# A change to a kernel

A Trainium2 kernel in raw Bass. Each change is traced through the code before it is run; then its result is given, and at the end why.

## The inputs

From the reference program:

~~~python
D_MODEL = 1024
BATCH = 1
SEQ = 512
DEPTH = 2
DEC_BATCH = 1
DEC_SEQ = 32
PAST_LEN = 256
CHUNK = 64
A_PAST_CHUNKS = 8
N_HEADS_A = 8
HEAD_DIM_A = 64
REL_MIN = -(CHUNK - 1)
REL_MAX = 2 * CHUNK
N_REL = REL_MAX - REL_MIN + 1
N_HEADS_B = 4
HEAD_K_B = 64
HEAD_V_B = 128
GATE_RANK = 16
GATE_NORM = 16.0
CONV_W = 31
D_FF = 4 * D_MODEL
N_AB_LAYERS = (DEPTH + 1) // 2
N_C_LAYERS = DEPTH // 2
EPS = 1e-6
WA = N_HEADS_A * HEAD_DIM_A
KB = N_HEADS_B * HEAD_K_B
VB = N_HEADS_B * HEAD_V_B
P_AB = 3 * WA + 2 * KB + 2 * VB + GATE_RANK
kernel_name = "chunk_band_gla_conformer_hybrid_step"
_drawn_inputs = setup_inputs
def setup_inputs(seed: int = 0) -> dict:
    key = jax.random.key(seed)
    ks = jax.random.split(key, 32)
    def nrm(k, shape, scale):
        return jax.random.normal(k, shape, jnp.float32) * scale
    la_len = min(A_PAST_CHUNKS * CHUNK, PAST_LEN)
    return {
        "x_prompt": nrm(ks[0], (BATCH, SEQ, D_MODEL), 1.0),
        "x_sample": nrm(ks[1], (DEC_BATCH, DEC_SEQ, D_MODEL), 1.0),
        "cache_a_k": nrm(ks[2], (N_AB_LAYERS, DEC_BATCH, la_len, N_HEADS_A, HEAD_DIM_A), 1.0),
        "cache_a_v": nrm(ks[3], (N_AB_LAYERS, DEC_BATCH, la_len, N_HEADS_A, HEAD_DIM_A), 1.0),
        "state_b": nrm(ks[4], (N_AB_LAYERS, DEC_BATCH, N_HEADS_B, HEAD_K_B, HEAD_V_B), 0.5),
        "cache_c": nrm(ks[5], (N_C_LAYERS, DEC_BATCH, CONV_W - 1, D_MODEL), 0.5),
        "norm_mix_g": 1.0 + nrm(ks[6], (DEPTH, D_MODEL), 0.02),
        "norm_ffn_g": 1.0 + nrm(ks[7], (DEPTH, D_MODEL), 0.02),
        "w_in_ab": nrm(ks[8], (N_AB_LAYERS, D_MODEL, P_AB), D_MODEL ** -0.5),
        "a_q_norm_g": 1.0 + nrm(ks[9], (N_AB_LAYERS, HEAD_DIM_A), 0.02),
        "a_k_norm_g": 1.0 + nrm(ks[10], (N_AB_LAYERS, HEAD_DIM_A), 0.02),
        "a_rel_bias": nrm(ks[11], (N_AB_LAYERS, N_HEADS_A, N_REL), 0.5),
        "b_gate_w_up": nrm(ks[12], (N_AB_LAYERS, GATE_RANK, KB), GATE_RANK ** -0.5),
        "b_gate_b": nrm(ks[13], (N_AB_LAYERS, KB), 0.1),
        "b_out_norm_g": 1.0 + nrm(ks[14], (N_AB_LAYERS, HEAD_V_B), 0.02),
        "w_out_ab": nrm(ks[15], (N_AB_LAYERS, D_MODEL, D_MODEL), D_MODEL ** -0.5),
        "c_w_pw1": nrm(ks[16], (N_C_LAYERS, D_MODEL, 2 * D_MODEL), D_MODEL ** -0.5),
        "c_b_pw1": nrm(ks[17], (N_C_LAYERS, 2 * D_MODEL), 0.02),
        "c_w_dw": nrm(ks[18], (N_C_LAYERS, CONV_W, D_MODEL), CONV_W ** -0.5),
        "c_b_dw": nrm(ks[19], (N_C_LAYERS, D_MODEL), 0.02),
        "c_ln_g": 1.0 + nrm(ks[20], (N_C_LAYERS, D_MODEL), 0.02),
        "c_ln_b": nrm(ks[21], (N_C_LAYERS, D_MODEL), 0.02),
        "c_w_pw2": nrm(ks[22], (N_C_LAYERS, D_MODEL, D_MODEL), D_MODEL ** -0.5),
        "c_b_pw2": nrm(ks[23], (N_C_LAYERS, D_MODEL), 0.02),
        "w_ffn_up": nrm(ks[24], (DEPTH, D_MODEL, D_FF), D_MODEL ** -0.5),
        "w_ffn_down": nrm(ks[25], (DEPTH, D_FF, D_MODEL), D_FF ** -0.5),
    }
def setup_inputs(seed=0):
    import zlib
    import numpy as np
    out = dict(_drawn_inputs(seed))
    spreads = {}
    factors = {'a_q_norm_g': 111.813,
     'b_out_norm_g': 16.531,
     'c_b_dw': 3.75,
     'c_ln_g': 141.157,
     'c_ln_b': 126.556,
     'c_b_pw2': 96.759,
     'norm_ffn_g': 5.043,
     'a_rel_bias': 4.889}
    for name, (base, spread) in spreads.items():
        noise = np.random.default_rng([zlib.crc32(name.encode()), seed]).standard_normal(out[name].shape)
        drawn = base * np.exp(spread * noise) if base else spread * noise
        out[name] = __import__('jax').numpy.asarray(drawn.astype(out[name].dtype))
    for name, factor in factors.items():
        out[name] = (out[name] * factor).astype(out[name].dtype)
    return out
~~~

## The kernel

This version passes the check below. Parts that the changes do not touch are left out, as marked.

~~~python
from contextlib import ExitStack
import concourse.bass as bass
from concourse import mybir
F32 = mybir.dt.float32
F32R = mybir.dt.float32r
ACT = mybir.ActivationFunctionType
ALU = mybir.AluOpType
AX = mybir.AxisListType
P = 128
D = 1024
KT = D // P
SEQ, DEC = 512, 32
TOK = SEQ + DEC
HALF = TOK // 2
TT = SEQ // P
# ... lines 16 to 18 left out
HB, DKB, DVB = 4, 64, 128
PAST = 256
# ... lines 21 to 24 left out
CW = SEQ + PAD + DEC + 2
PE_TAPS = 11
# ... lines 27 to 38 left out
T_Q, T_K, T_V, T_QB, T_KB, T_VB, T_GB = 0, 4, 8, 12, 14, 16, 20
N_PROJ = 24
def tile0(u):
    return 8 + 2 * u + (2 if u >= U_PW2 else 0)
def levels():
    return [64 >> n for n in range(7)]
def hybrid_kernel(nc, x_prompt, x_sample, cache_a_k, cache_a_v, state_b, cache_c, norm_mix_g, norm_ffn_g,
                  w_in_ab, a_q_norm_g, a_k_norm_g, a_rel_bias, b_gate_w_up, b_gate_b, b_out_norm_g, w_out_ab,
                  c_w_pw1, c_b_pw1, c_w_dw, c_b_dw, c_ln_g, c_ln_b, c_w_pw2, c_b_pw2, w_ffn_up, w_ffn_down,
                  y_prompt, y_sample, ak_prompt, av_prompt, ak_sample, av_sample, sb_prompt, sb_sample,
                  cc_prompt, cc_sample):
    ctx = ExitStack()
    def sb(stack, name, shape, dt=F32):
        return stack.enter_context(nc.sbuf_tensor(name, shape, dt))
    def sem(name):
        return ctx.enter_context(nc.semaphore(name))
    resid = sb(ctx, "resid", [P, KT, TOK])
    with ExitStack() as over:
        w_raw = sb(over, "w_raw", [P, 2, KT, 256])
    lq0 = sb(ctx, "lq0", [P, 2 * KT * 256])[:, 0:7 * TOK].rearrange("p (l b t) -> p l b t", l=7, b=2)
    with ExitStack() as over:
        w_h, w_l = [], []
        for n in range(2):
            w_h.append(sb(over, f"w_h{n}", [P, KT, 256], F32R))
            w_l.append(sb(over, f"w_l{n}", [P, KT, 256], F32R))
    lev = sb(ctx, "lev", [P, 2, 2 * KT * 256])[:, :, 0:7 * TOK].rearrange("p n (l t) -> p n l t", l=7)
    ident = sb(ctx, "ident", [P, P])
# ... lines 66 to 72 stand in the diff
    eps = sb(ctx, "eps", [P, 1])
    w_dw = sb(ctx, "w_dw", [P, KT, CONV])
    w_dw_h = sb(ctx, "w_dw_h", [P, KT, PE_TAPS], F32R)
    w_dw_l = sb(ctx, "w_dw_l", [P, KT, PE_TAPS])
    cc_T = sb(ctx, "cc_T", [P, KT, PAD])
    gate_w = sb(ctx, "gate_w", [RANK, HB * DKB])
    state = sb(ctx, "state", [P, 2, DVB])
    state_s = sb(ctx, "state_s", [P, 2, DVB])
    sq = sb(ctx, "sq", [P, 2, CW])
    sumsq = sb(ctx, "sumsq", [P, TOK])
    rstd = sb(ctx, "rstd", [P, CW])
    xn = sb(ctx, "xn", [P, 3, TOK])
    small = sb(ctx, "small", [P, 16])
    with ExitStack() as over:
        x_h = sb(over, "x_h", [P, KT, TOK], F32R)
        x_l = sb(over, "x_l", [P, KT, TOK], F32R)
        xf_h = sb(over, "xf_h", [P, KT, TOK], F32R)
        odd_h = sb(over, "odd_h", [P, KT, TOK], F32R)
        xf_l = sb(over, "xf_l", [P, KT, TOK], F32R)
        odd_l = sb(over, "odd_l", [P, KT, TOK], F32R)
        hid_h, hid_l = (x_h, odd_h), (x_l, odd_l)
        relu = sb(over, "relu", [P, 2, TOK])
        relu2 = sb(over, "relu2", [P, 2, TOK])
    with ExitStack() as over:
        v_rows = sb(over, "v_rows", [P, TT + 1, HA * DA])
        vb_rows = sb(over, "vb_rows", [P, TT + 1, HB * DVB])
        with ExitStack() as att:
            k_rows = sb(att, "k_rows", [P, TT + 1, HA * DA])
            ck_T = sb(att, "ck_T", [P, 4, PAST])
        kd = sb(over, "kd", [P, 2, TOK])
# ... lines 103 to 109 stand in the diff
        with ExitStack() as mix:
            x_rows = sb(mix, "x_rows", [P, TT + 1, D])
            dw_rows = sb(mix, "dw_rows", [CONV, D])
            cc_rows = sb(mix, "cc_rows", [PAD, D])
        with ExitStack() as mix:
            proj = sb(mix, "proj", [P, N_PROJ, TOK])
            lr = sb(mix, "lr", [RANK, TOK])
            with ExitStack() as part:
                qk_sq = sb(part, "qk_sq", [P, 8, TOK])
                wlr = sb(part, "wlr", [P, KT, RANK])
                wlr_h = sb(part, "wlr_h", [P, KT, P], F32R)
                wlr_l = sb(part, "wlr_l", [P, KT, P], F32R)
            with ExitStack() as part:
                ck_rows = sb(part, "ck_rows", [P, 2, HA * DA])
                cv_rows = sb(part, "cv_rows", [P, 2, HA * DA])
                bias = sb(part, "bias", [P, 2, 512])
                prob = sb(part, "prob", [P, 4, 512])
                prob_T = sb(part, "prob_T", [P, 2, 512])
                mean_row = sb(part, "mean_row", [P, 2 * P])
                pick_row = sb(part, "pick_row", [P, HB, P])
            with ExitStack() as part:
                lq1 = sb(part, "lq1", [P, 7, 2, TOK // 2])
                lone_q1 = sb(part, "lone_q1", [P, 2, TOK])
            rel = sb(mix, "rel", [HA, NREL])
# ... lines 134 to 144 left out
        y_rows = sb(over, "y_rows", [P, 2, TT + 1, P])
        y_fin = sb(over, "y_fin", [P, 2, TOK])
# ... lines 147 to 152 left out
    ps = ctx.enter_context(nc.psum_tensor("ps", [P, 8, 512], F32))
    rel_dram = nc.dram_tensor("rel_scratch", (HA, P, 640), F32, kind="Internal").ap()
# ... lines 155 to 162 left out
    def frames(c):
        return slice(c * P, c * P + (P if c < TT else DEC))
    def width(c):
        return P if c < TT else DEC
    x_landed = [sem(f"x_landed{c}") for c in range(TT + 1)]
    gains_landed, rows_landed = sem("gains_landed"), sem("rows_landed")
    late_landed = sem("late_landed")
    w_landed = [sem("w_landed0"), sem("w_landed1")]
    w_hi, w_lo = sem("w_hi"), sem("w_lo")
    consts = sem("consts")
    gains_T, gains_ready = sem("gains_T"), sem("gains_ready")
    r_ready = sem("r_ready")
    vec_T = sem("vec_T")
    vec_ready = sem("vec_ready")
    gemm_done = sem("gemm_done")
    slot_free = [sem("slot_free0"), sem("slot_free1")]
    sq_ready, sumsq_step, ms_ready, std_ready, rstd_ready = (sem(n) for n in (
        "sq_ready", "sumsq_step", "ms_ready", "std_ready", "rstd_ready"))
    xn_ready, xh_ready, xl_ready = sem("xn_ready"), sem("xh_ready"), sem("xl_ready")
    relu2_done, hidh_done, hidl_done = sem("relu2_done"), sem("hidh_done"), sem("hidl_done")
    wlr_hi, wlr_lo = sem("wlr_hi"), sem("wlr_lo")
    qk_sq_ready, qk_ms, qk_std, qk_norm = (sem(n) for n in ("qk_sq_ready", "qk_ms", "qk_std", "qk_norm"))
    rel_built, rel_stored, bias_landed, bias_ready = (sem(n) for n in (
        "rel_built", "rel_stored", "bias_landed", "bias_ready"))
    lr_done, lr_ready, gate_done, gate_abs, gate_min, gate_ln, bt_ready, eb_ready = (sem(n) for n in (
        "lr_done", "lr_ready", "gate_done", "gate_abs", "gate_min", "gate_ln", "bt_ready", "eb_ready"))
# ... lines 189 to 196 stand in the diff
    lev_diff, lev_exp, lev_ready, kd_diff, kd_exp, kd_ready, kd_T, kd_rows_ready = (sem(n) for n in (
        "lev_diff", "lev_exp", "lev_ready", "kd_diff", "kd_exp", "kd_ready", "kd_T", "kd_rows_ready"))
    pairs_done, masked_done, pair_ready, kv_done, state_ready, ob_done, ob_ready = (sem(n) for n in (
        "pairs_done", "masked_done", "pair_ready", "kv_done", "state_ready", "ob_done", "ob_ready"))
    ob_sq, ob_gated, ob_ms, ob_std, ob_rstd, ob_spread, ob_cat = (sem(n) for n in (
        "ob_sq", "ob_gated", "ob_ms", "ob_std", "ob_rstd", "ob_spread", "ob_cat"))
    w_dw_hi, w_dw_lo, glu_hi, glu_lo, diag_ready, taps_done = (
        sem(n) for n in ("w_dw_hi", "w_dw_lo", "glu_hi", "glu_lo", "diag_ready", "taps_done"))
    glu_edges, conv_step, conv_ready, cvmean, cv_centred, cv_sq, cv_var, cv_std, cv_norm, cv_silu = (
        sem(n) for n in ("glu_edges", "conv_step", "conv_ready", "cvmean", "cv_centred", "cv_sq",
                         "cv_var", "cv_std", "cv_norm", "cv_silu"))
    y_ready, y_T, y_stage = sem("y_ready"), sem("y_T"), sem("y_stage")
    y_stored = [sem("y_stored0"), sem("y_stored1")]
    a_step, v_step, p_step = sem("a_step"), sem("v_step"), sem("p_step")
    stored = sem("stored")
    def sum_flat(n):
        return ps[:, 4 + 2 * n:6 + 2 * n, :].rearrange("p a b -> p (a b)")
    def keys(n):
        return (n % 5 + 1) * P if n % 5 < TT else PAST + DEC
    def kd_bank(n):
        return 6 - 2 * n
    def rows_group(g):
        if g < 15:
            c, kind = g // 3, g % 3
            M = width(c)
# ... lines 222 to 224 left out
    block = ctx.enter_context(nc.Block())
# ... lines 226 to 228 left out
    def _(sp):
        xp = x_prompt[0].rearrange("(c p) d -> c p d", p=P)
        for c in range(TT):
            sp.dma_start(x_rows[:, c, :], xp[c]).then_inc(x_landed[c], 16)
        sp.dma_start(x_rows[0:DEC, TT, :], x_sample[0]).then_inc(x_landed[TT], 16)
        def stream(u0, units, source, first=False):
            if first:
                for s in range(2):
                    sp.dma_start(w_raw[:, s], source(s)).then_inc(w_landed[s], 16)
            with sp.Fori(1 if first else 0, units // 2) as i:
# ... lines 239 to 244 left out
        def ffn(layer, u0):
            for n, (way, c) in enumerate(FFN_ORDER):
                src = (columns(w_ffn_up[layer], c * D) if way == "up"
                       else columns(w_ffn_down[layer][c * D:(c + 1) * D, :]))
                stream(u0 + 4 * n, 4, src)
        stream(U_IN, 12, columns(w_in_ab[0]), first=True)
        sp.wait_ge(pairs_done, 10)
# ... lines 252 to 256 left out
        yp = y_prompt[0].rearrange("(c p) d -> p c d", p=P)
        for k in range(KT):
            sp.wait_ge(y_stage, 2 * (k + 1))
            sp.dma_start(yp[:, :, k * P:(k + 1) * P], y_rows[:, k % 2, 0:TT, :]).then_inc(y_stored[k % 2], 16)
            sp.dma_start(y_sample[0][:, k * P:(k + 1) * P], y_rows[0:DEC, k % 2, TT, :])\
                .then_inc(y_stored[k % 2], 16)
        for n in range(2):
            sp.wait_ge(y_stored[n], 32 * (KT // 2))
    @block.gpsimd
    def _(pool):
        steps = [0]
        def own(ins):
            ins.then_inc(p_step, 1)
            steps[0] += 1
            pool.wait_ge(p_step, steps[0])
        pool.memset(ones[:], 1.0)
        pool.memset(mean_d[:], 1.0 / D)
        pool.memset(eps[:], EPS)
        pool.memset(wlr_h[:].bitcast(F32), 0.0)
        pool.memset(wlr_l[:].bitcast(F32), 0.0)
        pool.memset(mean_ha[:], 0.0)
        own(pool.memset(ident[:], 0.0))
        own(pool.affine_select(out=ident[:], in_=ident[:], compare_op=ALU.not_equal, fill=1.0, base=0,
                               pattern=[[-1, P]], channel_multiplier=1))
        own(pool.memset(mean_ha[0:DA, 0:DA], 1.0 / DA))
# ... lines 282 to 288 stand in the diff
            own(pool.affine_select(out=second, in_=second, compare_op=ALU.is_ge, fill=0.0, base=0,
# ... lines 290 to 296 stand in the diff
            if first:
                pool.tensor_copy(sumsq[:], sq[:, parity, 0:TOK]).then_inc(sumsq_step, 1)
            else:
                pool.wait_ge(sumsq_step, k + 8 * n)
                pool.tensor_tensor(sumsq[:], sumsq[:], sq[:, parity, 0:TOK], ALU.add).then_inc(sumsq_step, 1)
        def sum_all(n):
            sum_squares(n, 0, 0, True)
            for k in range(1, 4):
                sum_squares(n, k, k % 2, False)
            with pool.Fori(1, KT // 4) as i:
                for q in range(4):
                    sum_squares(n, i * 4 + q, q % 2, False)
        for k in range(KT):
            sum_squares(0, k, k % 2, k == 0)
        pool.wait_ge(rel_built, 3)
        pool.dma_start(rel_dram, rel_u[:].to_broadcast((HA, P, 640))).then_inc(rel_stored, 16)
        pool.wait_ge(rel_stored, 16)
        pool.wait_ge(qk_norm, 10)
        pool.wait_ge(lr_done, 1)
        pool.dma_start(ck_rows[:], cache_a_k[0, 0].rearrange("(a p) h d -> p a (h d)", p=P)).then_inc(late_landed, 16)
        pool.dma_start(cv_rows[:], cache_a_v[0, 0].rearrange("(a p) h d -> p a (h d)", p=P)).then_inc(late_landed, 16)
        def load_bias(h):
            src = bass.AP(tensor=rel_dram.tensor, offset=h * P * 640 + P - 1, ap=[[640 - 1, P], [1, 512]])
            pool.dma_start(bias[:, h % 2, :], src).then_inc(bias_landed, 16)
            pool.wait_ge(bias_landed, 16 * (h + 1))
# ... lines 322 to 327 left out
        pool.affine_select(out=pick_row[:], in_=pick_row[:], compare_op=ALU.not_equal, fill=1.0, base=0,
                               pattern=[[-1, HB], [0, P]], channel_multiplier=1).then_inc(rows_made, 1)
        def other_head_zero(n):
            for b in range(2):
                rows = slice((1 - b) * DKB, (2 - b) * DKB)
                own(pool.memset(lq[n][rows, :, b, :], 0.0))
                pool.memset(lone_q[n][rows, b, :], 0.0).then_inc(zeros_ready, 1)
                pool.wait_ge(zeros_ready, 2 * n + b + 1)
# ... lines 336 to 340 left out
        for rows, prompt, sample in ((k_rows, ak_prompt, ak_sample), (v_rows, av_prompt, av_sample)):
            pool.dma_start(prompt[0, 0].rearrange("(c p) h d -> p c (h d)", p=P), rows[:, 0:TT, :])\
                .then_inc(stored, 16)
            pool.dma_start(sample[0, 0].rearrange("t h d -> t (h d)"), rows[0:DEC, TT, :]).then_inc(stored, 16)
# ... lines 345 to 366 left out
    def _(act):
# ... lines 368 to 373 left out
        for at, n, src in ((V_MIX, 16, rows(norm_mix_g)), (V_FFN, 16, rows(norm_ffn_g))):
            act.dma_start(vec_rows[at:at + n, :], src).then_inc(gains_landed, 16)
        for at, n, src in ((V_B1, 16, rows(c_b_pw1)), (V_BDW, 8, rows(c_b_dw)), (V_LNG, 8, rows(c_ln_g)),
                           (V_LNB, 8, rows(c_ln_b)), (V_B2, 8, rows(c_b_pw2)), (V_GB, 2, rows(b_gate_b)),
                           (V_ON, 1, b_out_norm_g)):
            act.dma_start(vec_rows[at:at + n, :], src).then_inc(rows_landed, 16)
        for at, src in ((V_QG, a_q_norm_g), (V_KG, a_k_norm_g)):
            for b in range(2):
                act.dma_start(vec_rows[at:at + 1, b * DA:(b + 1) * DA], src).then_inc(rows_landed, 16)
# ... lines 383 to 388 left out
        def split_hi(u, i, d):
# ... lines 390 to 393 left out
            act.activation(w_h[s][:], w_raw[:, s], ACT.Copy).then_inc(w_hi, 1)
        def phase(u0, units, evacuate, first=None):
            if first:
                for s in range(2):
                    split_hi(u0, 0, s + 1)
                    if s == 0:
                        first()
                    evacuate(0, s)
            with act.Fori(1 if first else 0, units // 2) as i:
# ... lines 403 to 413 left out
        def hi_gain(x0, xh, k, gain, ready, at):
            act.wait_ge(ready, at)
            act.activation(xh[:, k, :] if isinstance(k, int) else
                           xh[:, bass.ds(k, 1), :].rearrange("p o t -> p (o t)"), resid_tile(k), ACT.Copy,
                           scale=vecs[:, bass.ds(k + gain, 1)]).then_inc(xh_ready, 1)
# ... lines 419 to 429 left out
        act.activation(w_dw_h[:], w_dw[:, :, 0:PE_TAPS], ACT.Copy).then_inc(w_dw_hi, 1)
        act.activation(wlr_h[:, :, 0:RANK], wlr[:], ACT.Copy).then_inc(wlr_hi, 1)
        def norm(n, x0):
            frame_std(n)
            for k in range(KT):
                act.wait_ge(xn_ready, k + 1)
                act.activation(x_h[:, k, :], xn[:, k % 3, :], ACT.Copy).then_inc(xh_ready, 1)
# ... lines 437 to 449 left out
        phase(0, 4, squares_qk, first=before_squares)
# ... lines 451 to 454 left out
        for g in range(0, 17, 2):
            act.wait_ge(rows_T, g + 1)
            dst, src = rows_group(g)
            act.activation(dst, src, ACT.Copy).then_inc(rows_out[0], 1)
        def exp_scores(n):
            M, nk = width(n % 5), keys(n)
# ... lines 461 to 463 left out
        def copy_probT(n):
            M, nk = width(n % 5), keys(n)
# ... lines 466 to 469 left out
            ins = act.activation(prob_T[:, n % 2, 0:full], ps[:, 2 + n % 2, 0:full], ACT.Copy)
            if nk % P:
                ins = act.activation(prob_T[0:nk % P, n % 2, full:full + M], ps[0:nk % P, 2 + n % 2, full:full + M],
                                     ACT.Copy)
            ins.then_inc(probT_ready, 1)
        def copy_o(n):
# ... lines 476 to 478 left out
            act.activation(proj[b:b + DA, T_Q + h // 2, frames(c)], ps[b:b + DA, 4 + n % 2, 0:width(c)],
                           ACT.Copy).then_inc(o_copied, 1)
        def copy_lone_q(n):
            act.wait_ge(zeros_ready, 2 * (n + 1))
            for b in range(2):
                rows = slice(b * DKB, (b + 1) * DKB)
                ins = act.activation(lone_q[n][rows, b, :], proj[rows, T_QB + n, :], ACT.Copy)
            ins.then_inc(lone_ready, 1)
        def exp_decays(n):
            if n < 2:
                act.wait_ge(gate_done, n + 1)
                own(act.activation(halves(gl_a[:, n, :]), sum_ps(n), ACT.Abs, bias=vecs[:, V_GB + n:V_GB + n + 1]))
                act.activation(gl_a[:, n, :], gl_a[:, n, :], ACT.Exp, scale=-1.0).then_inc(gate_abs, 1)
# ... lines 492 to 494 left out
            if n == 6:
                act.wait_ge(bt_ready, 10)
                act.activation(eb, bt, ACT.Exp, scale=1.0 / 16).then_inc(eb_ready, 1)
            if 7 <= n < 9:
                act.wait_ge(kd_diff, n - 6)
                act.activation(kd[:, n - 7, :], kd[:, n - 7, :], ACT.Exp, scale=1.0 / 16).then_inc(kd_exp, 1)
            if n == 23:
                copy_lone_q(0)
            if 9 <= n < 23 and n % 2 == 1:
                l = (n - 9) // 2
                cols = slice(0, SEQ if l < 2 else TOK)
                act.wait_ge(lev_diff, 2 * (l + 1))
                act.activation(lev[:, :, l, cols], lev[:, :, l, cols], ACT.Exp, scale=1.0 / 16).then_inc(lev_exp, 1)
        for t in range(5 * HA + 6):
            if t >= 6:
                copy_o(t - 6)
            if 4 <= t < 5 * HA + 4:
                copy_probT(t - 4)
            if 1 <= t < 5 * HA + 1:
                exp_scores(t - 1)
                exp_decays(t - 1)
        for n in range(2):
            act.wait_ge(kd_T, n + 1)
            src = kd_bank(n)
            act.activation(kd_rows[:, 0:TT, n * P:(n + 1) * P], ps[:, src, :].rearrange("p (c f) -> p c f", f=P),
                           ACT.Copy)
            act.activation(kd_rows[0:DEC, TT, n * P:(n + 1) * P], ps[0:DEC, src + 1, 0:P], ACT.Copy)\
                .then_inc(kd_rows_ready, 1)
        copy_lone_q(1)
# ... lines 524 to 530 stand in the diff
                .then_inc(ob_ready, 1)
            if m == 3:
                act.activation(proj[:, T_GB:T_GB + 4, :], proj[:, T_GB:T_GB + 4, :], ACT.Silu).then_inc(silu_done, 1)
            if m == 13:
                act.wait_ge(pairs_done, 10)
                split_hi(U_OUT, 0, 0)
            if m in (11, 12):
                square_ob(m - 11)
        square_ob(2)
        square_ob(3)
        for k in range(KT):
            if k == 0:
                act.wait_ge(ob_done, 20)
                act.wait_ge(state_ready, 20)
                act.wait_ge(stored, 16 * 4)
            if k == 4:
                act.wait_ge(ob_ms, 1)
                act.activation(halves(rstd[:, 0:TOK]), sum_ps(0), ACT.Sqrt, bias=eps[:, 0:1])\
                    .then_inc(ob_std, 1)
            if k < 4:
                src = proj[:, T_Q + k, :]
            else:
                act.wait_ge(ob_cat, k - 3)
                src = proj[:, T_VB + k - 4, :]
            act.activation(x_h[:, k, :], src, ACT.Copy).then_inc(xh_ready, 1)
# ... lines 556 to 564 left out
        def hidden(layer, c, u0):
            base = 4 * 8 * layer + 8 * c
            def evacuate(i, s):
                for m in range(2):
# ... lines 569 to 571 left out
                    act.activation(hid_h[c % 2][:, bass.ds(i * 4 + (2 * s + m), 1), :].rearrange("p o t -> p (o t)"),
                                   relu2[:, m, :], ACT.Copy).then_inc(hidh_done, 1)
            return evacuate
        def ffn(layer, u0, last):
            for n, (way, c) in enumerate(FFN_ORDER):
                u = u0 + 4 * n
                if way == "up":
                    phase(u, 4, hidden(layer, c, u), first=(lambda: frame_std(2 * layer + 1)) if c == 0 else None)
# ... lines 580 to 585 left out
        def gate(i, s):
# ... lines 587 to 592 left out
            act.activation(glu_h[:, s, :], glu[:, bass.ds(m, 1), :].rearrange("p o t -> p (o t)"), ACT.Copy)\
                .then_inc(glu_hi, 1)
        def diagonals(i, s):
            m = i * 2 + s
            for t in range(PE_TAPS):
                for part, w in ((diag_h, w_dw_h[:].bitcast(F32)), (diag_l, w_dw_l[:])):
                    w = w.rearrange("p k c -> p (k c)")
                    ins = act.activation(part[:, s, t, :], ident[:], ACT.Identity,
                                         scale=w[:, bass.ds(m * PE_TAPS + t, 1)])
# ... lines 602 to 617 left out
        act.activation(ccn[:, 0, :], flat(0)[0:PAD, :], ACT.Copy).then_inc(slot_free[0], 1)
# ... lines 619 to 626 left out
        for k in range(KT):
# ... lines 628 to 630 left out
            for to, of in ((slice(0, SEQ), slice(0, SEQ)), (slice(SEQ, TOK), slice(SEQ + PAD, SEQ + PAD + DEC))):
                ins = act.activation(xn[:, k % 3, to], cv[:, k, of], ACT.Silu, scale=vecs[:, V_LNG + k:V_LNG + k + 1],
# ... lines 633 to 635 left out
            act.activation(x_h[:, k, :], xn[:, k % 3, :], ACT.Copy).then_inc(xh_ready, 1)
        act.wait_ge(stored, 16 * 8)
        phase(U_PW2, 4, squares_of(3, U_PW2, V_FFN + 8))
        def y_out(u):
            for i in range(2):
                for s in range(2):
                    if u + 2 * i + s + 1 < U_END:
                        split_hi(u, i, s + 1)
                    for m in range(2):
# ... lines 645 to 649 left out
                        act.activation(y_rows[:, k % 2, 0:TT, :], b[:, 0:SEQ].rearrange("p (c f) -> p c f", f=P),
                                       ACT.Copy).then_inc(y_stage, 1)
                        act.activation(y_rows[0:DEC, k % 2, TT, :], b[0:DEC, 512:512 + P], ACT.Copy)\
# ... lines 653 to 655 left out
    def _(pe):
# ... lines 657 to 659 left out
        for k in range(KT):
            if k >= 2:
                pe.wait_ge(slot_free[k % 2], k // 2)
            for c in range(TT + 1):
                if k == 0:
                    pe.wait_ge(x_landed[c], 16)
                M = width(c)
# ... lines 667 to 677 left out
        def mean_of(dst, src, w, n=HALF, start=True, stop=True):
            for a in range(2):
                ins = pe.matmul(dst[:, a, :], w[:], src[:, a * n:(a + 1) * n], start=start, stop=stop)
# ... lines 681 to 684 left out
        def tile(s, m, xh, xl, ready=None):
            for k in range(KT):
                if ready:
                    ready(k)
                w = slice(m * P, (m + 1) * P)
                for q, (a, b) in enumerate(((w_h, xh), (w_h, xl), (w_l, xh))):
# ... lines 691 to 716 left out
        def qk_mean(i, s):
            pe.wait_ge(qk_sq_ready, 8)
            pe.wait_ge(qk_norm, i * 2 + (s + 1))
            src = qk_sq[:, bass.ds(i * 2 + s, 1), :].rearrange("p o t -> p (o t)")
            mean_of(sum_ps(s), src, mean_ha).then_inc(qk_ms, 1)
        project(4, 8, x_h, x_l, before=qk_mean)
        pe.wait_ge(wlr_lo, 1)
        pe.wait_ge(qk_std, 8)
        for k in range(KT):
            for q, (a, b) in enumerate(((wlr_h, x_h), (wlr_h, x_l), (wlr_l, x_h))):
# ... lines 727 to 733 left out
        for g in range(17):
# ... lines 735 to 741 left out
            for n in range(4):
                if g < 15:
                    c = g // 3
                    src = proj[:, (T_K, T_V, T_VB)[g % 3] + n, frames(c)]
                    ins = pe.transpose(ps[0:width(c), g % 4, n * P:(n + 1) * P], src, ident[:])
# ... lines 747 to 750 left out
        def scores(n):
            h, c = n // 5, n % 5
            b, M = h % 2 * DA, width(c)
# ... lines 754 to 757 left out
            if c < TT:
# ... lines 759 to 765 left out
        def turn(n):
            M = width(n % 5)
# ... lines 768 to 774 left out
        def values(n):
            h, c = n // 5, n % 5
            b, M = h % 2 * DA, width(c)
# ... lines 778 to 781 left out
            for j, w in tiles:
                rows = v_rows[0:w, j, :] if c < TT else (cv_rows[:, j, :] if j < 2 else v_rows[0:w, TT, :])
# ... lines 784 to 786 left out
        pe.wait_ge(rows_out[0], 9)
        pe.wait_ge(rows_out[1], 8)
        for t in range(5 * HA + 5):
            if t < 5 * HA:
                scores(t)
            if 3 <= t < 5 * HA + 3:
                turn(t - 3)
            if t == 5:
                pe.wait_ge(gate_min, 2)
            if t >= 5:
                values(t - 5)
        pe.wait_ge(o_copied, 5 * HA)
        for n in range(2):
            pe.wait_ge(kd_ready, n + 1)
            for c in range(TT + 1):
                M = width(c)
                dst = ps[0:M, kd_bank(n), c * P:(c + 1) * P] if c < TT else ps[0:M, kd_bank(n) + 1, 0:P]
                ins = pe.transpose(dst, kd[:, n, frames(c)], ident[:])
            ins.then_inc(kd_T, 1)
        def head_of(m):
            return 2 * (m // 10) + m % 2, m % 10 // 2, m % 2 * DKB
        def pairs(d):
            g, c = d // 5, d % 5
            M = width(c)
            if c == 0:
                pe.wait_ge(lone_ready, g + 1)
                pe.wait_ge((lev_ready, lq1_ready)[g], 1)
            for half in range(2):
                if d == 0:
                    if half == 0:
# ... lines 817 to 822 stand in the diff
                        l, q = proj[:, T_KB + g, frames(c)], lone_q[g][:, :, frames(c)]
                    else:
                        w = levels()[n]
                        l = lev[:, g, n, frames(c)]
                        q = lq[g][:, n, :, c * DKB:c * DKB + M // 2].rearrange("p b (a c) -> p b a c", c=w)
                        out = out.rearrange("p b (a h c) -> p b a h c", h=2, c=w)[:, :, :, 1, :]
                    ins = pe.matmul(out, l, q, start=True, stop=True)
                ins.then_inc(pairs_done, 1)
        def outputs(m):
            h, c, b = head_of(m)
            M = width(c)
            if m >= 2:
                pe.wait_ge(state_ready, m - 1)
            pe.matmul(ps[b:b + DKB, 6 + m % 2, 0:DVB], kd_rows[0:M, c, h * DKB:(h + 1) * DKB],
                      vb_rows[0:M, c, h * DVB:(h + 1) * DVB], start=True, stop=True).then_inc(kv_done, 1)
            pe.wait_ge(pair_ready, m // 2 + 1)
            if m >= 2:
                pe.wait_ge(ob_ready, m - 1)
            o = ps[:, 4 + m % 2, 0:M]
            ins = pe.matmul(o, vb_rows[0:M, c, h * DVB:(h + 1) * DVB], pair[0:M, m // 2 % 2, m % 2, 0:M], start=True,
                            stop=(c == 0))
            if c:
                st = state if c < TT else state_s
                ins = pe.matmul(o, st[b:b + DKB, h // 2, :], qe[b:b + DKB, h // 2, frames(c)], start=False, stop=True)
# ... lines 847 to 870 left out
        def ffn(layer, u0, x0, last):
            for n, (way, c) in enumerate(FFN_ORDER):
                u = u0 + 4 * n
                if way == "up":
# ... lines 875 to 878 left out
                    continue
# ... lines 880 to 886 left out
        def gated(i, d):
            s = d % 2
            pe.wait_ge(w_lo, i * 2 + (U_PW1 + d + 1))
            for m in range(2):
                pe.wait_ge(slot_free[m], i * 2 + tile0(U_PW1 + d) // 2)
                first = isinstance(i, int) and i + d + m == 0
                tile(s, m, x_h, x_l, (lambda k: pe.wait_ge(xl_ready, X_MIX1 + k + 1)) if first else None)
        def add_taps(i, d):
# ... lines 895 to 898 left out
            for t in range(PE_TAPS):
                for q, (a, b) in enumerate(((diag_h, glu_h), (diag_h, glu_l), (diag_l, glu_h))):
# ... lines 901 to 905 left out
        def add_mean(i, d, start=False, stop=False):
            pe.wait_ge(conv_ready, i * 2 + (d + 2))
            src = cv[:, bass.ds(i * 2 + d, 1), :].rearrange("p o t -> p (o t)")
            return mean_of(sum_ps(0, CW // 2), src, mean_d, CW // 2, start, stop)
# ... lines 910 to 937 left out
        def last_down(u, h, l):
            def rows_of(k):
# ... lines 940 to 942 left out
                for c in range(TT + 1):
                    ins = pe.transpose(sum_flat(k % 2)[0:width(c), c * P:(c + 1) * P], y_fin[:, k % 2, frames(c)],
# ... lines 945 to 958 left out
    def _(dve):
# ... lines 960 to 975 left out
        def phase(u0, units, evacuate, first=None):
            if first:
                for s in range(2):
                    split_lo(u0, 0, s + 1)
                    if s == 0:
                        first()
                    evacuate(0, s)
            with dve.Fori(1 if first else 0, units // 2) as i:
# ... lines 984 to 986 left out
        def lo_gain(k, x0, xl, xh, gain):
            dve.wait_ge(xh_ready, k + (x0 + 1))
            r, l, h = at(resid, k), at(xl, k), at(xh, k).bitcast(F32)
            dve.scalar_tensor_tensor(out=l, in0=r, scalar=vecs[:, bass.ds(k + gain, 1)], in1=h,
                                     op0=ALU.mult, op1=ALU.subtract).then_inc(xl_ready, 1)
# ... lines 992 to 995 left out
        def lo(k, x0, src):
            dve.wait_ge(xh_ready, x0 + k + 1)
            dve.tensor_tensor(x_l[:, k, :], src, x_h[:, k, :].bitcast(F32), ALU.subtract).then_inc(xl_ready, 1)
        def norm(n, x0, gain):
            dve.wait_ge(std_ready, n + 1)
            own(dve.reciprocal(rstd[:, 0:TOK], sumsq[:]))
            for k in range(KT + 1):
                if k < KT:
                    if k >= 3:
                        dve.wait_ge(xl_ready, x0 + k - 2)
                    dve.scalar_tensor_tensor(out=xn[:, k % 3, :], in0=resid[:, k, :],
                                             scalar=vecs[:, gain + k:gain + k + 1], in1=rstd[:, 0:TOK],
                                             op0=ALU.mult, op1=ALU.mult).then_inc(xn_ready, 1)
# ... lines 1009 to 1023 left out
        for k in range(4):
            dve.tensor_scalar(g_qk[:, k:k + 1], vecs[:, V_QG:V_QG + 1], DA ** -0.5, None, ALU.mult)
# ... lines 1026 to 1040 left out
        def scaled(i, s, u0):
            for m in range(2):
                dve.wait_ge(gemm_done, i * 4 + (tile0(u0 + s) + m + 1))
                dve.tensor_tensor(halves(at(proj, i * 4 + (2 * (u0 + s) + m))), slot(m), halves(r_tok), ALU.mult)\
                    .then_inc(slot_free[m], 1)
        def evac_rest(i, s):
# ... lines 1047 to 1051 left out
            dve.scalar_tensor_tensor(out=at(proj, t), in0=at(proj, t), scalar=g_qk[:, bass.ds(t, 1)],
                                     in1=rstd[:, 0:TOK], op0=ALU.mult, op1=ALU.mult).then_inc(qk_norm, 1)
        phase(0, 4, lambda i, s: scaled(i, s, 0), first=lambda: frame_scale(0))
# ... lines 1055 to 1059 left out
        dve.tensor_tensor(halves(lr[:]), ps[0:RANK, 4:6, 0:HALF], halves(r_tok)[0:RANK], ALU.mult)\
            .then_inc(lr_ready, 1)
        for g in range(1, 17, 2):
            dve.wait_ge(rows_T, g + 1)
            dst, src = rows_group(g)
            dve.tensor_copy(dst, src).then_inc(rows_out[1], 1)
        def biased(n):
            h, c = n // 5, n % 5
            M, nk = width(c), keys(n)
            first = 512 - nk if c < TT else 384 - PAST
# ... lines 1070 to 1075 left out
            dve.tensor_tensor_reduce(prob[0:M, b, 0:nk], ps[0:M, n % 2, 0:nk], bias[0:M, h % 2, first:first + nk],
                                     1.0, -3.0e38, ALU.add, ALU.max, small[0:M, b:b + 1]).then_inc(score_read, 1)
            dve.wait_ge(score_read, n + 1)
            dve.tensor_scalar(small[0:M, 4 + b:5 + b], small[0:M, b:b + 1], -1.0, None, ALU.mult)\
                .then_inc(nmax_ready, 1)
        def normalised(n):
            M, nk, b = width(n % 5), keys(n), n % 4
            dve.wait_ge(exp_done, n + 1)
            own(dve.reciprocal(small[0:M, 12 + b:13 + b], small[0:M, 8 + b:9 + b]))
            dve.tensor_scalar(prob[0:M, b, 0:nk], prob[0:M, b, 0:nk], small[0:M, 12 + b:13 + b], None, ALU.mult)\
                .then_inc(prob_ready, 1)
        def by_halves(l):
            w = levels()[l]
            cols = slice(0, SEQ if l < 2 else TOK)
            return [t[:, :, cols].rearrange("p n (a h c) -> p n a h c", h=2, c=w) for t in (
                lev[:, :, l, :], bt, proj[:, T_KB:T_KB + 2, :], proj[:, T_QB:T_QB + 2, :])]
        def level_q(l, g):
            w = levels()[l]
            z, _, _, q = by_halves(l)
            for b in range(2):
                rows = slice(b * DKB, (b + 1) * DKB)
                out = lq[g][rows, l, b, 0:(SEQ if l < 2 else TOK) // 2].rearrange("p (a c) -> p a c", c=w)
                ins = dve.tensor_tensor(out, z[rows, g, :, 1, :], q[rows, g, :, 1, :], ALU.mult)
            return ins
        def prepare_gla(n):
            if 3 <= n < 5:
# ... lines 1102 to 1107 left out
                for c in range(TT + 1):
                    dve.tensor_tensor_scan(bt[:, g, frames(c)], ones[:, 0:width(c)], gl_b[:, frames(c)], 0.0,
                                           ALU.mult, ALU.add).then_inc(bt_ready, 1)
# ... lines 1111 to 1113 left out
            if 5 <= n < 7:
                for seg, w in ((slice(0, SEQ), P), (slice(SEQ, TOK), DEC)):
# ... lines 1116 to 1120 left out
            if 7 <= n < 21:
                l, pair = (n - 7) // 2, (n - 7) % 2
                w = levels()[l]
                z, b, k, q = by_halves(l)
                ref = b[:, pair, :, 0, w - 1:w].to_broadcast((P, z.shape[2], w))
                dve.tensor_tensor(z[:, pair, :, 0, :], ref, b[:, pair, :, 0, :], ALU.subtract)
                dve.tensor_tensor(z[:, pair, :, 1, :], b[:, pair, :, 1, :], ref, ALU.subtract).then_inc(lev_diff, 1)
            if 21 <= n < 23:
                dve.wait_ge(kd_exp, n - 20)
                dve.tensor_tensor(kd[:, n - 21, :], kd[:, n - 21, :], proj[:, T_KB + n - 21, :], ALU.mult)
                dve.wait_ge(eb_ready, 1)
                dve.scalar_tensor_tensor(out=qe[:, n - 21, :], in0=proj[:, T_QB + n - 21, :], scalar=DKB ** -0.5,
                                         in1=eb[:, n - 21, :], op0=ALU.mult, op1=ALU.mult).then_inc(kd_ready, 1)
            if 23 <= n < 37:
                l, pair = (n - 23) // 2, (n - 23) % 2
                dve.wait_ge(lev_exp, l + 1)
                z, b, k, q = by_halves(l)
                ins = dve.tensor_tensor(z[:, pair, :, 0, :], z[:, pair, :, 0, :], k[:, pair, :, 0, :], ALU.mult)
                if pair == 0:
                    ins = level_q(l, 0)
                if n == 36:
                    ins.then_inc(lev_ready, 1)
        for t in range(5 * HA + 2):
            if t >= 2:
                normalised(t - 2)
            if t < 5 * HA:
                biased(t)
# ... lines 1148 to 1171 stand in the diff
            dve.wait_ge(kv_done, m + 1)
            dve.wait_ge(ob_done, m + 1)
            kv = ps[b:b + DKB, 6 + m % 2, 0:DVB]
            st = (state if c < TT else state_s)[b:b + DKB, h // 2, :]
            if c == 0:
                dve.tensor_copy(st, kv).then_inc(state_ready, 1)
            else:
                last = frames(c).stop - 1
                dve.scalar_tensor_tensor(out=st, in0=st, scalar=eb[b:b + DKB, h // 2, last:last + 1], in1=kv,
                                         op0=ALU.mult, op1=ALU.add).then_inc(state_ready, 1)
        def gated_ob(h):
            dve.wait_ge(silu_done, 1)
            dve.wait_ge(ob_sq, h + 1)
            o = proj[:, T_VB + h, :]
            dve.scalar_tensor_tensor(out=o, in0=o, scalar=vecs[:, V_ON:V_ON + 1], in1=proj[:, T_GB + h, :],
                                     op0=ALU.mult, op1=ALU.mult).then_inc(ob_gated, 1)
        for d in range(10):
            mask_pairs(d)
            if d >= 1:
                new_state(2 * d - 2)
                new_state(2 * d - 1)
            if d < 4:
                if d == 0:
                    dve.wait_ge(zeros_ready, 4)
                for l in range(2 * d, min(2 * d + 2, 7)):
                    ins = level_q(l, 1)
                if d == 3:
                    ins.then_inc(lq1_ready, 1)
# ... lines 1200 to 1212 left out
        for h in range(HB + 1):
            if h < HB:
                dve.wait_ge(ob_spread, h + 1)
                o = halves(proj[:, T_VB + h, :])
                dve.tensor_tensor(o, sum_ps(1 - h % 2), o, ALU.mult).then_inc(ob_cat, 1)
# ... lines 1218 to 1234 left out
        def hidden(layer, c, u0):
            base = 32 * layer + 8 * c
            def evacuate(i, s):
                for m in range(2):
# ... lines 1239 to 1241 left out
                    dve.scalar_tensor_tensor(out=halves(relu[:, m, :]), in0=slot(m), scalar=0.0, in1=halves(r_tok),
                                             op0=ALU.max, op1=ALU.mult).then_inc(slot_free[m], 1)
# ... lines 1244 to 1247 left out
        def ffn(layer, u0, last):
            for n, (way, c) in enumerate(FFN_ORDER):
                u = u0 + 4 * n
                if way == "up":
                    phase(u, 4, hidden(layer, c, u), first=(lambda: frame_scale(2 * layer + 1)) if c == 0 else None)
# ... lines 1253 to 1260 left out
        def glu_conv(i, s):
# ... lines 1262 to 1265 left out
            for to, ps_part, frames_ in ((PAD, ps[:, 2, 0:HALF], slice(0, HALF)),
                                         (PAD + HALF, ps[:, 3, 0:SEQ - HALF], slice(HALF, SEQ)),
                                         (2 * PAD + SEQ, ps[:, 3, SEQ - HALF:HALF], slice(SEQ, TOK))):
                n = frames_.stop - frames_.start
                ins = dve.scalar_tensor_tensor(out=u[:, to:to + n], in0=ps_part,
                                               scalar=vecs[:, bass.ds(m + V_B1, 1)], in1=sig[:, s, frames_],
                                               op0=ALU.add, op1=ALU.mult)
# ... lines 1273 to 1277 left out
            for n, t in enumerate(taps):
# ... lines 1279 to 1282 left out
                src = u[:, t:t + CW]
                if n == 0:
                    ins = dve.tensor_scalar(y, src, tap, vecs[:, bass.ds(m + V_BDW, 1)], ALU.mult, ALU.add)
                elif n == 1:
                    dve.wait_ge(conv_ready, m + 1)
                    ins = dve.tensor_scalar(odd, src, tap, None, ALU.mult)
# ... lines 1289 to 1292 left out
                    continue
                else:
                    dve.wait_ge(conv_step, m * (len(taps) + 1) + (n - 1))
                    ins = dve.scalar_tensor_tensor(out=to, in0=src, scalar=tap, in1=to, op0=ALU.mult, op1=ALU.add)
# ... lines 1297 to 1312 left out
        for k in range(KT):
            y = cv[:, k, :].rearrange("p (a t) -> p a t", a=2)
            dve.scalar_tensor_tensor(out=y, in0=sum_ps(0, CW // 2), scalar=-1.0, in1=y, op0=ALU.mult, op1=ALU.add)\
# ... lines 1316 to 1318 left out
        for k in range(KT + 1):
            if k < KT:
                dve.tensor_tensor(cv[:, k, :], cv[:, k, :], rstd[:], ALU.mult).then_inc(cv_norm, 1)
# ... lines 1322 to 1340 left out
    ctx.close()
# ... lines 1342 to 1368 left out
~~~

## The check

Each version is built for the chip and then run in the instruction-level simulator with its race detector on. The run must end, and the outputs must be finite and agree with the reference within bounds. A version can fail by a data race, a semaphore race, a deadlock, NaN or inf, wrong values, a read of memory that it has not written, or a refusal by the build. The simulator fills memory that was never written with NaN and refuses most reads of bytes that still belong to an earlier tile. The race detector takes semaphore waits and drains, with what follows from them, as order. Queue order serves between TensorE's matmuls and transposes, except in the row-tile case below; on another engine it does not order a compute instruction's write after an earlier compute instruction's read, whatever the distance. It also counts as data races, when nothing orders them, two engines on one PSUM bank and 32-partition quadrant, reads included; two matmuls from different row tiles of one tiling mode into one bank and quadrant; and two Pool instructions in which different Q7 cores both read or both write the same 16 partitions, the cores being counted from each operand's start partition. A wait on an engine's compute instruction covers its earlier compute instructions. Most reads of SBUF or PSUM bytes last written under another tensor's name are refused, padding included.

## Change 1, to the kernel above

~~~diff
--- before.py
+++ after.py
@@ -66,7 +66,7 @@
     ones = sb(ctx, "ones", [P, P])
     mean_d = sb(ctx, "mean_d", [P, P])
     mean_ha = sb(ctx, "mean_ha", [P, P])
-    masks = sb(ctx, "masks", [P, 8, P])
+    masks = sb(ctx, "masks", [P, 5, P])
     vec_rows = sb(ctx, "vec_rows", [V_N, P])
     vecs = sb(ctx, "vecs", [P, V_N])
     g_qk = sb(ctx, "g_qk", [P, 8])
@@ -103,7 +103,7 @@
         qe = sb(over, "qe", [P, 2, TOK])
         kd_rows = sb(over, "kd_rows", [P, TT + 1, HB * DKB])
     with ExitStack() as over:
-        masked = sb(over, "masked", [P, 8, 2, P])
+        masked = sb(over, "masked", [P, 7, 2, P])
         pair = sb(over, "pair", [P, 2, 2, P])
     with ExitStack() as over:
         sb(over, "under_x", [P, 2, KT, TOK])
@@ -189,8 +189,8 @@
     rows_T = sem("rows_T")
     rows_out = [sem("rows_out_a"), sem("rows_out_v")]
     silu_done, rows_made = sem("silu_done"), sem("rows_made")
-    zeros_ready, lone_ready, lq1_ready, banks_zero = (sem(n) for n in (
-        "zeros_ready", "lone_ready", "lq1_ready", "banks_zero"))
+    zeros_ready, lone_ready, lq1_ready, banks_zero, corners_ready = (sem(n) for n in (
+        "zeros_ready", "lone_ready", "lq1_ready", "banks_zero", "corners_ready"))
     score_done, score_read, nmax_ready, exp_done, prob_ready, probT_done, probT_ready, o_done, o_copied = (
         sem(n) for n in ("score_done", "score_read", "nmax_ready", "exp_done", "prob_ready", "probT_done",
                          "probT_ready", "o_done", "o_copied"))
@@ -282,7 +282,7 @@
         pool.memset(mean_ha[DA:P, DA:P], 1.0 / DA).then_inc(consts, 1)
         pool.wait_ge(consts, 1)
         own(pool.memset(masks[:], 0.0))
-        for n, s in enumerate(levels()):
+        for n, s in enumerate(levels()[3:]):
             second = masks[:, n, :].rearrange("p (a h c) -> p a h c", h=2, c=s)[:, :, 1, :]
             na = P // (2 * s)
             own(pool.memset(second, DKB ** -0.5))
@@ -290,7 +290,7 @@
                                    pattern=[[-2 * s, na], [0, s]], channel_multiplier=1))
             own(pool.affine_select(out=second, in_=second, compare_op=ALU.is_ge, fill=0.0, base=s - 1,
                                    pattern=[[2 * s, na], [0, s]], channel_multiplier=-1))
-        pool.affine_select(out=masks[:, 7, :], in_=masks[:, 7, :], compare_op=ALU.not_equal, fill=DKB ** -0.5,
+        pool.affine_select(out=masks[:, 4, :], in_=masks[:, 4, :], compare_op=ALU.not_equal, fill=DKB ** -0.5,
                            base=0, pattern=[[-1, P]], channel_multiplier=1).then_inc(consts, 1)
         def sum_squares(n, k, parity, first):
             pool.wait_ge(sq_ready, k + (8 * n + 1))
@@ -524,7 +524,22 @@
         def square_ob(h):
             act.wait_ge(ob_ready, (9, 10, 19, 20)[h])
             act.activation(ob_sqs[h], proj[:, T_VB + h, :], ACT.Square).then_inc(ob_sq, 1)
+        def corners(d):
+            M = width(d % 5)
+            act.wait_ge(pairs_done, 2 * d + 1)
+            if d >= 2:
+                act.wait_ge(pair_ready, d - 1)
+            for n, w in enumerate(levels()[:3]):
+                for j in range(0, M - w, 2 * w):
+                    src = ps[j:j + w, n // 2, n % 2 * 256:n % 2 * 256 + 256].rearrange("p (b i) -> p b i", b=2)
+                    ins = act.activation(masked[j:j + w, 6 * (d % 2), :, j + w:j + 2 * w], src[:, :, j + w:j + 2 * w],
+                                         ACT.Copy, scale=DKB ** -0.5)
+            ins.then_inc(corners_ready, 1)
+        act.wait_ge(banks_zero, 2)
+        corners(0)
         for m in range(20):
+            if m % 2 == 0 and m < 18:
+                corners(m // 2 + 1)
             h, c = 2 * (m // 10) + m % 2, m % 10 // 2
             act.wait_ge(ob_done, m + 1)
             act.activation(proj[:, T_VB + h, frames(c)], ps[:, 4 + m % 2, 0:width(c)], ACT.Copy)\
@@ -817,6 +832,8 @@
                         pe.wait_ge(banks_zero, 1)
                 else:
                     pe.wait_ge(masked_done, 2 * (d - 1) + half + 1)
+                    if half == 0:
+                        pe.wait_ge(corners_ready, d)
                 for n in range(4 * half + (0 if c < TT or half else 2), 4 * half + 4):
                     out = ps[0:M, n // 2, n % 2 * 256:n % 2 * 256 + 256].rearrange("p (b i) -> p b i", b=2)[:, :, 0:M]
                     if n == 7:
@@ -1148,24 +1165,27 @@
                 prepare_gla(t)
         dve.wait_ge(o_copied, 5 * HA)
         dve.memset(ps[:, 0:4, :], 0.0).then_inc(banks_zero, 1)
+        dve.memset(masked[:, 0:7:6], 0.0).then_inc(banks_zero, 1)
         def mask_pairs(d):
             c = d % 5
-            M, l0 = width(c), (0 if c < TT else 2)
+            M = width(c)
             if d:
                 dve.wait_ge(pair_ready, d)
             for half in range(2):
-                ls = slice(4 * half + (0 if half else l0), 4 * half + 4)
+                ls = slice(3, 4) if half == 0 else slice(4, 8)
                 dve.wait_ge(pairs_done, 2 * d + half + 1)
                 src = ps[0:M, 0:4, :].rearrange("p a (l b i) -> p (a l) b i", l=2, b=2)[:, ls, :, 0:M]
                 for b in range(2):
-                    ins = dve.tensor_tensor(masked[0:M, ls, b, 0:M], src[:, :, b, :], masks[0:M, ls, 0:M], ALU.mult)
-                    if b == 0:
-                        continue
-                    ins.then_inc(masked_done, 1)
+                    ins = dve.tensor_tensor(masked[0:M, ls.start - 2:ls.stop - 2, b, 0:M], src[:, :, b, :],
+                                            masks[0:M, ls.start - 3:ls.stop - 3, 0:M], ALU.mult)
+                ins.then_inc(masked_done, 1)
             dve.wait_ge(masked_done, 2 * d + 2)
+            dve.wait_ge(corners_ready, d + 1)
             if d >= 2:
                 dve.wait_ge(ob_done, 2 * d - 2)
-            dve.tensor_reduce(pair[0:M, d % 2, :, 0:M], masked[0:M, l0:8, :, 0:M].rearrange("p l b i -> p b i l"),
+            first = d % 2
+            dve.tensor_reduce(pair[0:M, d % 2, :, 0:M],
+                              masked[0:M, first:first + 6, :, 0:M].rearrange("p l b i -> p b i l"),
                               AX.X, ALU.add).then_inc(pair_ready, 1)
         def new_state(m):
             h, c, b = 2 * (m // 10) + m % 2, m % 10 // 2, m % 2 * DKB
~~~

### Trace

1. The diff in order.
 - `masks` shrinks from 8 to 5 slots and `masked` from 8 to 7. The footprint falls.
 - A semaphore `corners_ready` is added.
 - Pool builds masks for `levels()[3:]` in slots 0 to 3, and the diagonal goes to slot 4.
 - ACT gains `corners(d)`. It reads PSUM banks 0 and 1, writes `masked` slot 0 or 6, waits `pairs_done`, `pair_ready` and `banks_zero`, and increments `corners_ready`.
 - PE waits `corners_ready >= d` before half 0 of `pairs(d)`.
 - DVE adds a memset of `masked[:, 0:7:6]` as the second `banks_zero` increment. `mask_pairs` now handles levels 3 to 7 and reduces six slots.

2. Mask contents. Levels are 64, 32, 16, 8, 4, 2, 1. `levels()[3:]` gives 8, 4, 2, 1 in slots 0 to 3, and `masks[:, 4, :]` holds the diagonal. DVE uses `masks[0:M, ls.start - 3:ls.stop - 3, 0:M]`. Half 0, `slice(3, 4)`, gives slot 0 (w = 8). Half 1, `slice(4, 8)`, gives slots 1 to 4 (4, 2, 1, diagonal). The indices agree.

3. `masked` slots. `ls.start - 2` puts level 3 in slot 1 and levels 4 to 7 in slots 2 to 5. For d even the reduce takes slots 0 to 5, for d odd slots 1 to 6. `corners` writes `6 * (d % 2)`, which is slot 0 or 6. Each sum therefore takes five masked levels and one corner slot, and no other corner slot.

4. Do the corner blocks equal the old masks? The old mask kept rows p in [2sa, 2sa + s - 1] and columns in the second half of each 2s block, with value `DKB ** -0.5`. `corners` copies rows j to j+w and columns j+w to j+2w with that scale.
 - For M = 128, w = 64 gives j = 0; w = 32 gives j = 0, 64; w = 16 gives j = 0, 32, 64, 96.
 - The three sets of blocks are disjoint, so one slot can hold them all.
 - For M = 32 (d = 4, 9), w = 64 and 32 give empty ranges, and w = 16 gives j = 0, so `ins` is defined.
 - Stale data at d = 4: inside rows and columns 0 to 31, only [0:16, 16:32] was ever written by an earlier corner, and it is overwritten. The rest is zero from the memset. The values come out right.

5. Operand legality. ACT reads PSUM in fp32 and writes SBUF in fp32. Partition starts are 0, 32, 64 or 96 on both sides, and every later dim steps along the row. PE writes the second-half columns that the corners read, at the same `n // 2` and `n % 2 * 256`. Nothing illegal appears.

6. First writers of `masked`. Slots 0 and 6 are zeroed whole by the DVE memset. ACT's first write follows `act.wait_ge(banks_zero, 2)`, so it comes after that memset. Slots 1 to 5 are written over 0:M before the reduce, which waits `masked_done` at `2 * d + 2` and `corners_ready` at `d + 1`. `masked` plus `pair` may lie over `v_rows`, whose readers in `values` end before `o_copied` reaches 40, which DVE waits for. The waits on the store of `v_rows` ahead of these writes stand among lines left out, so that store is not judged.

7. Reuse of corner slots. corners(2) rewrites slot 0 after `pair_ready >= 1`, the reduce of d = 0. corners(9) waits `pair_ready >= 8`, the reduce of d = 7, which read slot 6. These are ordered.

8. Is there a cycle of waits? PE's pairs(1) needs `masked_done >= 1` and `corners_ready >= 1`, and corners(0) comes before ACT's loop. At m = 0 ACT runs corners(1), which needs `pairs_done >= 3`. PE can reach it whether outputs(0) and outputs(1) come first or not, since these need only `pair_ready >= 1` and, for m < 2, no `ob_ready`. At m = 2, `ob_ready` already stands at 2. At m = 16 corners(9) needs `pairs_done >= 19` with `ob_ready` at 16; the exact PE interleaving is left out. No printed line closes a cycle.

9. PSUM reuse by PE. Half 0 of pairs(d) writes banks 0 and 1 after `masked_done >= 2 * (d - 1) + 1` and `corners_ready >= d`, so DVE's and ACT's reads of the previous step are both finished. That side is closed.

10. Do ACT and DVE read one bank at the same time? ACT's corners(0) does `act.wait_ge(pairs_done, 2 * d + 1)`, here 1, then reads `ps[j:j + w, n // 2, ...]`. For n = 2 the bank is 1, columns 0 to 255, rows from 0, 32, 64 and 96, hence all four quadrants. DVE's mask_pairs(0), half 0, does `dve.wait_ge(pairs_done, 2 * d + half + 1)`, also 1. It reads `ps[0:M, 0:4, :]` rearranged to `(a l)` and sliced at 3:4. Index 3 is a = 1, l = 1, so bank 1, columns 256 to 511, all 128 rows. Both engines are therefore in bank 1, in all quadrants, at different columns.

11. Does any line order these two reads? DVE waits `corners_ready` only after both halves, just before the reduce. ACT's corners waits `banks_zero`, `pairs_done` and, from d = 2, `pair_ready >= d - 1`; none of these covers mask_pairs(d) half 0 of the same d. `masked_done` is never waited by ACT in `corners`. The two reads are released by the same increment and stay unordered. The Trainium skill's PSUM page says collisions go by bank and 32-partition quadrant, ScalarE reading against VectorE reading included, disjoint columns too. The check counts this as a data race.

12. A middle trip and the last. At d = 5 both wait `pairs_done >= 11`; ACT also waits `pair_ready >= 4` and DVE `pair_ready >= 5`, neither of which orders the pair. At d = 9, M = 32, ACT reads bank 1 rows 0 to 15 and DVE bank 1 rows 0 to 31, both in quadrant 0, after `pairs_done >= 19`. The clash recurs at every d. Bank 0 is read by ACT alone, and DVE's half 1 uses banks 2 and 3, so only bank 1 is shared.

13. Weighing. Mask indices, corner geometry, slot rotation and the PE waits hold. The unordered reads of bank 1 by ACT and DVE stand on every schedule, starting at d = 0. The forecast is a data race by PSUM bank conflict.

Verdict before the run: it fails with a data race (chance of passing: 4 in 100).

### Result

The version failed with a data race.

~~~text
PsumBankConflict: PSUM bank conflict (core 0): Activation READ(ps) and the earlier DVE READ(ps) both use PSUM bank 1, partitions 0-31, and nothing orders them: the earlier instruction is DVE instruction #383 and engine Activation is only synchronized with DVE instructions through #381.
Prior Instruction I-11130 : DVE TensorTensor out=[dt.float32@masked_set+384:[[1792, 128], [1, 128]]] in=[dt.float32@ps_set+896:[[4096, 128], [1, 128]], dt.float32@masks_set:[[640, 128], [1, 128]]] op=AluOpType.mult  update:S[masked_done]++1
Current Instruction I-1424 : ACT Activation out=[dt.float32@masked_set+16:[[1792, 16], [128, 2], [1, 16]]] in=[dt.float32@ps_set+528:[[4096, 16], [128, 2], [1, 16]], 0, 0.125, 0] func=ActivationFunctionType.Copy 
~~~

## Trying a fix

Steps 10 and 11 found this fault. The Activation read at `ps_set+528` is `corners(0)` with n = 2, j = 0 in bank 1. DVE's `ps_set+896` is level 3, b = 1 of `mask_pairs(0)`, half 0. The repair tried here puts one read after the other, at every d.

~~~diff
--- before.py
+++ after.py
@@ -1174,4 +1174,6 @@
             for half in range(2):
                 ls = slice(3, 4) if half == 0 else slice(4, 8)
+                if half == 0:
+                    dve.wait_ge(corners_ready, d + 1)
                 dve.wait_ge(pairs_done, 2 * d + half + 1)
                 src = ps[0:M, 0:4, :].rearrange("p a (l b i) -> p (a l) b i", l=2, b=2)[:, ls, :, 0:M]
@@ -1181,5 +1183,4 @@
                 ins.then_inc(masked_done, 1)
             dve.wait_ge(masked_done, 2 * d + 2)
-            dve.wait_ge(corners_ready, d + 1)
             if d >= 2:
                 dve.wait_ge(ob_done, 2 * d - 2)
~~~

DVE now reads bank 1 only after all of `corners(d)`. Towards the next step, `corners(d + 1)` waits `pairs_done` at 2d + 3, and PE issues that half only after `masked_done` reaches 2d + 1, so the reverse order holds too. The earlier wait still covers the reduce. `corners(d)` needs only `pair_ready` at d - 1 and earlier outputs, so no printed cycle closes. The left-out PE interleaving and faults hidden behind the first conflict remain the risk, a modest one. Chance of passing: 88 in 100.

The patched version passed the check.

The run confirms that the wait orders every pair of bank 1 reads and that the build and outputs hold; the patched version was not run on a chip. It cures the fault, and gives up the overlap of `corners(d)` with DVE's half 0, and with half 1 behind it in DVE's order. "`corners(d)` needs only `pair_ready` at d - 1 and earlier outputs" is false: it also waits `pairs_done` at 2d + 1. That closes no cycle.

## Why change 1 failed

The deciding rule is in the check and the Trainium skill's PSUM page: engines collide by bank and 32-partition quadrant, reads included, even at disjoint columns. Before the change DVE alone evacuated banks 0 to 3 of the pairs, so one engine's reads could not meet another's there. That page measured ScalarE-read against VectorE-read on trn2 as an error with mostly wrong data, so a chip is harmed when the reads overlap; this kernel on a chip is not run.

The trace in hindsight. Steps 10 and 11 decided it, and step 12's trips d = 5 and d = 9 hold on a recount. Step 6 left the store of `v_rows` unjudged and said only that `masked` may lie over it. Step 8 left the PE interleaving open. The failing run does not settle the PE interleaving. The pass of the patched version shows that, in its wait order, the check found no such race or deadlock; the left-out lines behind that stay unseen.

To carry over. When part of a PSUM evacuation moves to a second engine, list the bank and quadrant of each engine's reads; two engines' reads of one bank and quadrant need an order between them, even at disjoint columns, and waits of both engines for the same semaphore count give none.
